# A change to a kernel

A Trainium2 kernel in Tile for eight cores. Each change is traced through the code before it is run; then its result is given, and at the end why.

## The inputs

From the reference program:

~~~python
D_MODEL = 1024
BATCH = 1
SEQ = 2048
DEPTH = 1
GLA_HEADS = 4
GLA_WIDTH = 512
GLA_DV = GLA_WIDTH // GLA_HEADS
GLA_DK = GLA_DV // 2
GLA_KEY = GLA_HEADS * GLA_DK
GATE_RANK = 16
GATE_NORMALIZER = 16.0
GLA_CHUNK = 64
SG_GROUPS = 4
SG_WIDTH = 512
SG_CH = SG_WIDTH // SG_GROUPS
SG_CHUNK = 128
MIX_WIDTH = GLA_WIDTH + SG_WIDTH
D_FF = -(-8 * D_MODEL // (3 * 256)) * 256
NORM_EPS = 1e-5
W_Q = GLA_KEY
W_K = GLA_KEY
W_V = GLA_WIDTH
W_GLR = GATE_RANK
W_GOUT = GLA_WIDTH
W_SU = SG_WIDTH
W_SV = SG_WIDTH
IN_COLS = W_Q + W_K + W_V + W_GLR + W_GOUT + W_SU + W_SV
SPLITS = (W_Q,
          W_Q + W_K,
          W_Q + W_K + W_V,
          W_Q + W_K + W_V + W_GLR,
          W_Q + W_K + W_V + W_GLR + W_GOUT,
          W_Q + W_K + W_V + W_GLR + W_GOUT + W_SU)
kernel_name = "gla_sgu_parallel_hybrid_block"
_first_inputs = setup_float32
_narrow_inputs = setup_float32
~~~

The reference program's inputs, by name, type and shape, before any split over the cores:

~~~text
x: bfloat16 [1, 2048, 1024]
norm1_w: bfloat16 [1, 1024]
w_in: bfloat16 [1, 1024, 2576]
w_gate_up: bfloat16 [1, 16, 256]
b_gate_up: bfloat16 [1, 256]
gla_norm_w: bfloat16 [1, 128]
sg_ln_w: bfloat16 [1, 4, 128]
sg_ln_b: bfloat16 [1, 4, 128]
sg_w_s: bfloat16 [1, 4, 128, 128]
sg_b_s: bfloat16 [1, 4, 128]
w_out: bfloat16 [1, 1024, 1024]
norm2_w: bfloat16 [1, 1024]
w_ffn_gate: bfloat16 [1, 1024, 2816]
w_ffn_up: bfloat16 [1, 1024, 2816]
w_ffn_down: bfloat16 [1, 2816, 1024]
final_norm_w: bfloat16 [1024]
~~~

## The kernel

This version passes the check below.

~~~python
import numpy as np
import ml_dtypes
import concourse.bass as bass
import concourse.tile as tile
from concourse import libnrt, mybir
BF = mybir.dt.bfloat16
F32 = mybir.dt.float32
ACT = mybir.ActivationFunctionType
ALU = mybir.AluOpType
ENG = mybir.EngineType
GROUPS = [list(range(8))]
P = 128
KD = 8
T = 256
NT = 2
FF = 2816
NF = FF // P
EPS = 1e-5
def input_shard_spec():
    return {"x": (None, ("core_a", "core_b", "hbm"), None)}
def _bf(a):
    return np.ascontiguousarray(a.astype(ml_dtypes.bfloat16))
def kernel(tc, ins, outs):
    nc = tc.nc
    out = outs[0]
    x = ins["x"]
    w_in = ins["w_in"]
    w_out = ins["w_out"]
    w_g = ins["w_ffn_gate"]
    w_u = ins["w_ffn_up"]
    w_d = ins["w_ffn_down"]
    V, S, G, PE = nc.vector, nc.scalar, nc.gpsimd, nc.tensor
    jj, ii = np.meshgrid(np.arange(P), np.arange(P), indexing="ij")
    smask_d = nc.inline_tensor(_bf(jj <= ii), name="smask")
    rr, qq = np.meshgrid(np.arange(8), np.arange(8), indexing="ij")
    rank_d = nc.inline_tensor((qq < rr).astype(np.float32), name="rankmask")
    from contextlib import ExitStack
    with ExitStack() as es:
        cp = es.enter_context(tc.sbuf_pool(name="cst", bufs=1))
        wp = es.enter_context(tc.sbuf_pool(name="wts", bufs=1))
        ap = es.enter_context(tc.sbuf_pool(name="act", bufs=1))
        sp = es.enter_context(tc.sbuf_pool(name="scr", bufs=2))
        gl_cm = tc.sbuf_pool(name="gla", bufs=1)
        gl = gl_cm.__enter__()
        ps = es.enter_context(tc.psum_pool(name="ps", bufs=1))
        def psum(name, tag="mm", bufs=4, dtype=F32, cols=512):
            return ps.tile([P, cols], dtype, name=name, tag=tag, bufs=bufs)
        def route(arm):
            r = arm.logical % 8
            dst = libnrt.logical_to_physical_core_id(arm.logical - r, arm.node_id_4)
            pa = libnrt.PhysicalAddress.from_phys(dst)
            return r, pa, libnrt.get_dma_mask_from_physical(arm.pa.phys, dst)
        def arrivals(arm):
            base = arm.logical - arm.logical % 8
            dst = arm.pa.phys
            return sum(
                bin(libnrt.get_dma_mask_from_physical(libnrt.logical_to_physical_core_id(base + r, arm.node_id_4), dst)).count("1")
                for r in range(1, 8))
        es.enter_context(tc.manual_schedule(engines={ENG.PE, ENG.SP, ENG.DVE, ENG.Activation, ENG.Pool}))
        warm = cp.tile([P, 512], BF, name="warm")
        V.memset(warm[:], 0.0)
        S.preload_act_table_set("natural_log_exp_and_others")
        ident = cp.tile([P, P], BF, name="ident")
        G.memset(ident[:], 0.0)
        G.affine_select(out=ident[:], in_=ident[:], compare_op=ALU.not_equal, fill=1.0, base=0, pattern=[[-1, P]], channel_multiplier=1)
        def small(eng, dst, src):
            eng.dma_start(out=dst, in_=src)
        x_sb = gl.tile([P, NT, 1024], BF, name="x_sb")
        veca = cp.tile([8, P], BF, name="veca")
        vecg = cp.tile([2, P], BF, name="vecg")
        wgu = cp.tile([16, 256], BF, name="wgu")
        nc.sync.dma_start(out=x_sb[:, 0, :], in_=x[0, 0:P, :])
        small(nc.scalar, veca[:], ins["norm1_w"][:, :].rearrange("o (k p) -> (o k) p", p=P))
        nc.sync.dma_start(out=x_sb[:, 1, :], in_=x[0, P:2 * P, :])
        small(nc.scalar, wgu[:], ins["w_gate_up"][0, :, :])
        small(nc.scalar, vecg[:], ins["b_gate_up"][:, :].rearrange("o (k p) -> (o k) p", p=P))
        def win_load(t_, lo, n):
            return nc.sync.dma_start(out=t_, in_=w_in[0, :, lo:lo + n].rearrange("(k p) c -> p k c", p=P))
        def wtile(name, n, tag, bufs):
            return wp.tile([P, KD, n], BF, name=name, tag=tag, bufs=bufs)
        wglr = wtile("wglr", 16, "wglr", 1)
        win_load(wglr[:], 1024, 16)
        wqk = wtile("wqk", 512, "wA", 5)
        win_load(wqk[:, :, 256:512], 256, 256)
        wv = wtile("wv", 512, "wA", 5)
        win_load(wv[:], 512, 512)
        win_load(wqk[:, :, 0:256], 0, 256)
        wsv = wtile("wsv", 512, "wA", 5)
        win_load(wsv[:], 2064, 512)
        wsu = wtile("wsu", 512, "wA", 5)
        vecb = cp.tile([17, P], BF, name="vecb")
        smask = cp.tile([P, P], BF, name="smask")
        ws = cp.tile([P, 4, P], BF, name="ws")
        bs_row = cp.tile([P, 512], BF, name="bs_row")
        lnb_bc = cp.tile([P, 512], BF, name="lnb_bc")
        lnw_bc = cp.tile([P, 512], BF, name="lnw_bc")
        rmask = cp.tile([P, 8], F32, name="rmask")
        pid = nc.sync.partition_id()
        small(nc.sync, smask[:], smask_d[:, :])
        small(nc.sync, rmask[:], rank_d[bass.ds(pid, 1), :].broadcast_to([P, 8]))
        epsc = cp.tile([P, 1], F32, name="epsc")
        V.memset(epsc[:], EPS)
        win_load(wsu[:, :, 0:256], 1552, 256)
        mhalf = cp.tile([P, 8], F32, name="mhalf")
        V.memset(mhalf[:], -0.5)
        G.memset(bs_row[:], 0.0)
        ones_r = cp.tile([P, P], BF, name="ones_r")
        V.memset(ones_r[:], 1.0)
        ones_c = cp.tile([P, 1], BF, name="ones_c")
        V.memset(ones_c[:], 1.0)
        ones_f = cp.tile([P, P], F32, name="ones_f")
        V.memset(ones_f[:], 1.0)
        qz = gl.tile([P, 2, 2, T], BF, name="qz")
        V.memset(qz[:], 0.0)
        qgz = gl.tile([P, 2, 2, T], BF, name="qgz")
        V.memset(qgz[:], 0.0)
        def mean_eps(tmp, ss, n, scale):
            V.tensor_scalar(tmp[0:ss.shape[0], 0:n], ss, scale, EPS, ALU.mult, ALU.add)
        def rsq(dst, tmp, n):
            G.tensor_tensor(dst, tmp[0:dst.shape[0], 0:n], mhalf[0:dst.shape[0], 0:n], ALU.pow)
        def rstd_of(dst, ss, n, scale):
            tmp = sp.tile([P, 8], F32, name="ms", tag="ms")
            mean_eps(tmp, ss, n, scale)
            rsq(dst, tmp, n)
        def diags(cols):
            out_ = []
            for t in range(NT):
                dg = sp.tile([P, P], F32, name="dg", tag="dg")
                V.tensor_scalar(dg[:], ident[:], cols[:, t:t + 1], None, ALU.mult)
                out_.append(dg)
            return out_
        def row_mm(r_ps, dgs):
            for t in range(NT):
                PE.matmul(r_ps[:, t * P:(t + 1) * P], ones_f[:], dgs[t][:], start=True, stop=True, skip_group_check=True)
        def feat(dst_ps, w, src, c0, j):
            for k in range(KD):
                PE.matmul(dst_ps[:, j * T:(j + 1) * T], w[:, k, c0:c0 + P], src[:, k, :], start=(k == 0), stop=(k == KD - 1))
        def tok(dst_ps, w, src, t):
            for k in range(KD):
                PE.matmul(dst_ps[:], src[:, k, t * P:(t + 1) * P], w[:, k, :], start=(k == 0), stop=(k == KD - 1))
        wm_ps = psum("wm_ps")
        for i in range(5):
            PE.matmul(wm_ps[:], warm[:, 0:P], warm[:], start=True, stop=True)
        vT = cp.tile([P, 32], F32, name="vT")
        nT = ap.tile([P, KD, T], BF, name="nT", tag="nT", bufs=1)
        xT = gl.tile([P, KD, T], BF, name="xT")
        ss1 = cp.tile([P, NT], F32, name="ss1")
        rs1 = cp.tile([P, NT], F32, name="rs1")
        va_ps = ps.tile([P, 1024], BF, name="va_ps", tag="mm", bufs=4)
        PE.transpose(va_ps[:, 0:8], veca[:], ident[0:8, 0:8])
        V.tensor_copy(vT[:, 0:8], va_ps[:, 0:8])
        pts = []
        for t in range(NT):
            if t == 0:
                pt = [ps.tile([P, 4, P], BF, name="xT_ps", tag="tr", bufs=2) for _ in range(2)]
                where = [(k // 4, k % 4) for k in range(KD)]
            else:
                pt = [ps.tile([P, 4, P], BF, name="xT_ps", tag="o", bufs=2) for _ in range(2)]
                pt.append(ps.tile([P, 4, P], BF, name="xT_ps", tag="mm", bufs=4))
                where = [(0, 0), (0, 1), (0, 2), (0, 3), (1, 0), (1, 1), (2, 0), (2, 1)]
            for k in range(KD):
                PE.transpose(pt[where[k][0]][:, where[k][1], :], x_sb[:, t, k * P:(k + 1) * P], ident[:])
            pts.append(pt)
            junk = sp.tile([P, 1024], BF, name="junk", tag="junk", bufs=1)
            S.activation(junk[:], x_sb[:, t, :], ACT.Square, accum_out=ss1[:, t:t + 1])
            if t == 1:
                ms1 = sp.tile([P, 8], F32, name="ms", tag="ms")
            for hf in range(2):
                ksl = slice(hf * 4, hf * 4 + 4)
                if t == 1 and hf == 1:
                    for k in range(4, 6):
                        S.activation(nT[:, k, P:T], pt[1][:, k - 4, :], ACT.Copy, scale=vT[:, k:k + 1])
                    mean_eps(ms1, ss1[:], 2, 1.0 / 1024)
                    rsq(rs1[:], ms1, 2)
                    for k in range(6, 8):
                        V.tensor_scalar(nT[:, k, P:T], pt[2][:, k - 6, :], vT[:, k:k + 1], None, ALU.mult)
                    continue
                V.tensor_tensor(nT[:, ksl, t * P:(t + 1) * P], pt[hf][:],
                                vT[:, hf * 4:hf * 4 + 4].unsqueeze(2).broadcast_to([P, 4, P]), ALU.mult)
            if t == 1:
                for i in range(10):
                    PE.matmul(wm_ps[:, 0:P], warm[:, 0:P], warm[:, 0:P], start=True, stop=True)
        for hf in range(2):
            S.copy(xT[:, hf * 4:hf * 4 + 4, 0:P], pts[0][hf][:])
        S.copy(xT[:, 6:8, P:T], pts[1][2][:, 0:2, :])
        S.copy(xT[:, 0:4, P:T], pts[1][0][:])
        S.copy(xT[:, 4:6, P:T], pts[1][1][:, 0:2, :])
        glr_ps = psum("glr_ps")
        for t in range(NT):
            for k in range(KD):
                PE.matmul(glr_ps[:, t * 16:(t + 1) * 16], nT[:, k, t * P:(t + 1) * P], wglr[:, k, :], start=(k == 0), stop=(k == KD - 1), skip_group_check=True)
        glt = gl.tile([P, NT, 16], BF, name="glt")
        V.tensor_tensor(glt[:], glr_ps[:, 0:32].rearrange("p (t c) -> p t c", t=NT), rs1[:].unsqueeze(2).broadcast_to([P, NT, 16]), ALU.mult)
        k_ps = psum("k_ps")
        for k in range(4):
            PE.matmul(k_ps[:, 0:T], wqk[:, k, 256:256 + P], nT[:, k, :], start=(k == 0), stop=False)
        vg_ps = ps.tile([P, 1024], BF, name="vg_ps", tag="mm", bufs=4)
        for t in range(NT):
            PE.transpose(vg_ps[0:16, 128 + t * P:128 + (t + 1) * P], glt[:, t, :], ident[:])
        PE.transpose(vg_ps[:, 0:2], vecg[:], ident[0:2, 0:2])
        glr = gl.tile([16, T], BF, name="glr")
        V.tensor_copy(glr[:], vg_ps[0:16, 128:128 + T])
        V.tensor_copy(vT[:, 8:10], vg_ps[:, 0:2])
        dg1 = diags(rs1)
        for k in range(4, KD):
            PE.matmul(k_ps[:, 0:T], wqk[:, k, 256:256 + P], nT[:, k, :], start=False, stop=(k == KD - 1))
        gk = [psum("gk_ps", tag="o", bufs=2) for m in range(2)]
        for m in range(2):
            PE.matmul(gk[m][:, 0:T], wgu[:, m * P:(m + 1) * P], glr[:], start=True, stop=True)
        r1_ps = psum("r1_ps")
        row_mm(r1_ps, dg1)
        R1 = gl.tile([P, T], F32, name="R1")
        V.tensor_copy(R1[:], r1_ps[:, 0:T])
        feat(k_ps, wqk, nT, 256 + P, 1)
        nTs = gl.tile([P, KD, T], BF, name="nTs")
        G.tensor_tensor(nTs[:], nT[:], R1[:].unsqueeze(1).broadcast_to([P, KD, T]), ALU.mult)
        R1b = R1[:].unsqueeze(1).broadcast_to([P, 2, T])
        za = gl.tile([P, 2, T], F32, name="za")
        zm = gl.tile([P, 2, T], F32, name="zm", tag="zm", bufs=1)
        B = gl.tile([P, 2, T], F32, name="B")
        bt = gl.tile([P, 3, 2], F32, name="bt")
        nbt = gl.tile([P, 2], F32, name="nbt")
        DD = gl.tile([P, 3, 2], F32, name="DD")
        ekt = gl.tile([P, 2, T], BF, name="ekt")
        ktot = gl.tile([P, 2, T], BF, name="ktot")
        k_sb = gl.tile([P, 2, T], BF, name="k_sb")
        v_sb = gl.tile([P, NT, 512], BF, name="v_sb")
        for m in range(2):
            S.activation(za[:, m, :], gk[m][:, 0:T], ACT.Abs, bias=vT[:, 8 + m:9 + m])
            S.activation(za[:, m, :], za[:, m, :], ACT.Exp, scale=-1.0)
            S.activation(za[:, m, :], za[:, m, :], ACT.Ln, bias=1.0)
            V.tensor_scalar(zm[:, m, :], gk[m][:, 0:T], vT[:, 8 + m:9 + m], 0.0, ALU.add, ALU.min)
        V.tensor_tensor(k_sb[:], k_ps[:].rearrange("p (m t) -> p m t", m=2), R1b, ALU.mult)
        for m in range(2):
            V.tensor_tensor_scan(B[:, m, :], zm[:, m, :], za[:, m, :], 0.0, ALU.add, ALU.subtract)
            V.tensor_scalar(bt[:, 0:3:2, m], B[:, m, P - 1:T:P], 1.0 / 16, None, ALU.mult)
            for t in range(NT):
                S.activation(ekt[:, m, t * P:(t + 1) * P], B[:, m, t * P:(t + 1) * P], ACT.Exp, scale=-1.0 / 16, bias=bt[:, 2 * t, m:m + 1])
        vps = []
        for t in range(NT):
            v_ps = psum("v_ps")
            tok(v_ps, wv, nT, t)
            vps.append(v_ps)
        V.tensor_scalar(v_sb[:, 0, :], vps[0][:], rs1[:, 0:1], None, ALU.mult)
        V.tensor_tensor(ktot[:, 0, :], k_sb[:, 0, :], ekt[:, 0, :], ALU.mult)
        V.tensor_tensor(bt[:, 1, :], bt[:, 2, :], bt[:, 0, :], ALU.subtract)
        S.activation(DD[:], bt[:], ACT.Exp)
        V.tensor_tensor(ktot[:, 1, :], k_sb[:, 1, :], ekt[:, 1, :], ALU.mult)
        S.activation(v_sb[:, 1, :], vps[1][:], ACT.Copy, scale=rs1[:, 1:2])
        kT = gl.tile([P, NT, 256], BF, name="kT")
        kt_ps = ps.tile([P, NT, 256], BF, name="kt_ps", tag="tr", bufs=2)
        for m in range(2):
            for t in range(NT):
                PE.transpose(kt_ps[:, t, m * P:(m + 1) * P], ktot[:, m, t * P:(t + 1) * P], ident[:])
        V.tensor_copy(kT[:], kt_ps[:])
        V.tensor_scalar(nbt[:], bt[:, 0, :], -1.0, None, ALU.mult)
        q_ps = psum("q_ps")
        feat(q_ps, wqk, nT, 0, 0)
        ut = [psum("ut_ps") for t in range(NT)]
        for t in range(NT):
            for m in range(2):
                for h in range(2):
                    hd = m * 2 + h
                    PE.matmul(ut[t][h * 64:(h + 1) * 64, m * P:(m + 1) * P], kT[:, t, hd * 64:(hd + 1) * 64], v_sb[:, t, hd * P:(hd + 1) * P],
                              start=True, stop=True, skip_group_check=True)
        u0 = gl.tile([P, 256], F32, name="u0")
        S.copy(u0[:], ut[0][:, 0:256])
        usend = gl.tile([P, 256], BF, name="usend")
        for m in range(2):
            ucopy = V.scalar_tensor_tensor(usend[:, m * P:(m + 1) * P], u0[:, m * P:(m + 1) * P], DD[:, 1, m:m + 1], ut[1][:, m * P:(m + 1) * P], ALU.mult, ALU.add)
        dsend = gl.tile([P, 2], F32, name="dsend")
        V.tensor_copy(dsend[:], DD[:, 2, :])
        urecv = gl.tile([P, 8, 256], BF, name="urecv")
        drecv = gl.tile([P, 8, 2], F32, name="drecv")
        with tc.collective(replica_groups=GROUPS, shared_outs=[urecv[:], drecv[:]], sems=2) as cc:
            inc = cc.remote_dma_broadcast_einops(urecv[:], usend[:], remote_sem=cc.sems[1], repeat="R p f -> S p R f")
            inc2 = cc.remote_dma_broadcast_einops(drecv[:], dsend[:], remote_sem=cc.sems[0], repeat="R p f -> S p R f")
            cc.wait_inc(cc.sems[0], inc2, acquire=[drecv[:]])
            cc.wait_inc(cc.sems[1], inc, acquire=[urecv[:]])
        held = win_load(wsu[:, :, 256:512], 1808, 256)
        tc.add_manual_dep(held.ins, ucopy.ins.name, mybir.DependencyInfo(mybir.DependencyClass.Sync, mybir.DependencyReason.DATA))
        small(nc.sync, lnw_bc[:], ins["sg_ln_w"][:, :, :].rearrange("o g c -> o (g c)").broadcast_to([P, 512]))
        small(nc.sync, lnb_bc[:], ins["sg_ln_b"][:, :, :].rearrange("o g c -> o (g c)").broadcast_to([P, 512]))
        small(nc.sync, vecb[0:8, :], ins["norm2_w"][:, :].rearrange("o (k p) -> (o k) p", p=P))
        small(nc.sync, vecb[8:9, :], ins["gla_norm_w"][:, :])
        small(nc.sync, vecb[9:17, :], ins["final_norm_w"][:].rearrange("(k p) -> k p", p=P))
        small(nc.sync, ws[:], ins["sg_w_s"][0, :, :, :].rearrange("g t s -> t g s"))
        small(nc.sync, bs_row[0:1, :], ins["sg_b_s"][:, :, :].rearrange("o g t -> o (g t)"))
        wgo = wtile("wgo", 512, "wA", 5)
        win_load(wgo[:], 1040, 512)
        wo = wp.tile([P, KD, 1024], BF, name="wo", tag="wo", bufs=1)
        for hf in (1, 0):
            nc.sync.dma_start(out=wo[:, hf * 4:hf * 4 + 4, :], in_=w_out[0, hf * 512:(hf + 1) * 512, :].rearrange("(k p) c -> p k c", p=P))
        fgroups = [(i * 512, 512) for i in range(5)] + [(2560, 256)]
        wgt, wut = [], []
        for gi, (lo, n) in enumerate(fgroups):
            for w, lst, nm in ((w_g, wgt, "wg"), (w_u, wut, "wu")):
                a = wtile(f"{nm}{gi}", 512, "wB", 6)[:, :, 0:n]
                nc.sync.dma_start(out=a, in_=w[0, :, lo:lo + n].rearrange("(k p) c -> p k c", p=P))
                lst.append(a)
        wdt = []
        for gi, (lo, n) in enumerate(fgroups):
            d = wp.tile([P, 4, 1024], BF, name=f"wd{gi}", tag="wA", bufs=5) if gi < 5 else wp.tile([P, KD, 1024], BF, name="wd5", tag="wo", bufs=1)
            nc.sync.dma_start(out=d[:, 0:n // P, :], in_=w_d[0, lo:lo + n, :].rearrange("(k p) c -> p k c", p=P))
            wdt.append(d)
        feat(q_ps, wqk, nT, P, 1)
        Bl = gl.tile([P, 2, 4, 64], F32, name="Bl", tag="zm", bufs=1)
        B4 = B[:].rearrange("p m (c j) -> p m c j", j=64)
        V.tensor_copy(Bl[:, :, 0, :], B4[:, :, 0, :])
        for m in range(2):
            V.tensor_tensor(Bl[:, m, 1:4, :], B4[:, m, 1:4, :], B4[:, m, 0:3, 63:64].broadcast_to([P, 3, 64]), ALU.subtract)
        Bl2 = Bl[:].rearrange("p m c j -> p m (c j)")
        en = gl.tile([P, 2, T], BF, name="en")
        S.activation(en[:], Bl2, ACT.Exp, scale=-1.0 / 16)
        ep = gl.tile([P, 2, T], BF, name="ep")
        S.activation(ep[:], Bl2, ACT.Exp, scale=1.0 / 16)
        eg = gl.tile([P, 2, T], BF, name="eg")
        S.activation(eg[:, :, 0:P], B[:, :, 0:P], ACT.Exp, scale=1.0 / 16)
        for m in range(2):
            S.activation(eg[:, m, P:T], B[:, m, P:T], ACT.Exp, scale=1.0 / 16, bias=nbt[:, m:m + 1])
        q_sb = gl.tile([P, 2, T], BF, name="q_sb")
        V.scalar_tensor_tensor(q_sb[:], q_ps[:].rearrange("p (m t) -> p m t", m=2), 0.125, R1b, ALU.mult, ALU.mult)
        kinv = gl.tile([P, 2, T], BF, name="kinv")
        V.tensor_tensor(kinv[:], k_sb[:], en[:], ALU.mult)
        kend = gl.tile([P, 4, P], BF, name="kend")
        kv4 = kinv[:].rearrange("p m (t c j) -> p (m t) c j", c=2, j=64)
        ep4 = ep[:].rearrange("p m (t c j) -> p (m t) c j", c=2, j=64)
        V.tensor_tensor(kend[:, :, 0:64], kv4[:, :, 0, :], ep4[:, :, 0, 63:64].broadcast_to([P, 4, 64]), ALU.mult)
        G.tensor_copy(kend[:, :, 64:P], kv4[:, :, 1, :])
        for h in range(2):
            hs = slice(h * 64, h * 64 + 64)
            V.tensor_tensor(qz[hs, h, :, :], q_sb[hs, :, :], ep[hs, :, :], ALU.mult)
        for h in range(2):
            hs = slice(h * 64, h * 64 + 64)
            G.tensor_tensor(qgz[hs, h, :, :], q_sb[hs, :, :], eg[hs, :, :], ALU.mult)
        Dm = gl.tile([P, 8, 2], F32, name="Dm")
        om = gl.tile([P, 8], F32, name="om")
        V.tensor_scalar(om[:], rmask[:], -1.0, 1.0, ALU.mult, ALU.add)
        Q = gl.tile([P, 8, 2], F32, name="Q")
        V.memset(Q[:, 6, :], 1.0)
        V.tensor_tensor(Dm[:], drecv[:], rmask[:].unsqueeze(2).broadcast_to([P, 8, 2]), ALU.mult)
        V.tensor_tensor(Dm[:], Dm[:], om[:].unsqueeze(2).broadcast_to([P, 8, 2]), ALU.add)
        for r in range(5, -1, -1):
            V.tensor_tensor(Q[:, r, :], Q[:, r + 1, :], Dm[:, r + 1, :], ALU.mult)
        W = gl.tile([P, 8, 2], F32, name="W")
        V.tensor_tensor(W[:, 0:7, :], Q[:, 0:7, :], rmask[:, 0:7].unsqueeze(2).broadcast_to([P, 7, 2]), ALU.mult)
        uw = gl.tile([P, 7, 256], BF, name="uw")
        for m, E in ((1, G), (0, V)):
            E.tensor_tensor(uw[:, :, m * P:(m + 1) * P], urecv[:, 0:7, m * P:(m + 1) * P], W[:, 0:7, m:m + 1].broadcast_to([P, 7, P]), ALU.mult)
        vh = gl.tile([P, NT, 512], BF, name="vh")
        vn = gl.tile([P, NT, 512], BF, name="vn")
        sT = gl.tile([P, NT, 4, P], BF, name="sT")
        svs = []
        for t in range(NT):
            sv_ps = psum("sv_ps")
            tok(sv_ps, wsv, nTs, t)
            sv = sp.tile([P, 512], BF, name="sv", tag="sv")
            S.activation(sv[:], sv_ps[:], ACT.Gelu)
            svs.append(sv)
        for t in range(NT):
            s_ps = psum("s_ps")
            for m in range(2):
                for h in range(2):
                    c0 = (m * 2 + h) * P
                    q0 = t * P
                    PE.matmul(s_ps[:, c0:c0 + 64], kinv[:, m, q0:q0 + P], qz[:, h, m, q0:q0 + 64], start=True, stop=True, skip_group_check=True)
                    PE.matmul(s_ps[:, c0 + 64:c0 + P], kend[:, m * 2 + t, :], qz[:, h, m, q0 + 64:q0 + P], start=True, stop=True, skip_group_check=True)
            V.tensor_tensor(sT[:, t, :, :], s_ps[:].rearrange("p (h i) -> p h i", h=4),
                            smask[:].unsqueeze(1).broadcast_to([P, 4, P]), ALU.mult)
        mvs, rss = [], []
        for t in range(NT):
            st6 = sp.tile([P, 4, 6], F32, name="st6", tag="st6")
            mv = sp.tile([P, 4, 2], F32, name="mv", tag="mv")
            for g in range(4):
                V.bn_stats(st6[:, g, :], svs[t][:, g * P:(g + 1) * P])
            for g in range(4):
                V.bn_aggr(mv[:, g, :], st6[:, g, :])
            rs = sp.tile([P, 4], F32, name="rs_ln", tag="rs_ln")
            rstd_of(rs[:], mv[:, :, 1], 4, 1.0)
            rss.append(rs)
            mvs.append(mv)
        su = gl.tile([P, 4, T], BF, name="su")
        su_pss = [psum("su_ps")]
        for i in range(2):
            feat(su_pss[0], wsu, nTs, i * P, i)
        si_ps = psum("si_ps")
        for r in range(7):
            PE.matmul(si_ps[:, 0:256], ident[:], uw[:, r, :], start=(r == 0), stop=(r == 6))
        sinb = gl.tile([P, NT, 256], BF, name="sinb")
        V.tensor_copy(sinb[:, 0, :], si_ps[:, 0:256])
        for m in range(2):
            ms_ = slice(m * P, (m + 1) * P)
            V.scalar_tensor_tensor(sinb[:, 1, ms_], si_ps[:, ms_], DD[:, 0, m:m + 1], u0[:, ms_], ALU.mult, ALU.add)
        vb_ps = ps.tile([P, 1024], BF, name="vb_ps", tag="tr", bufs=2)
        PE.transpose(vb_ps[:, 0:17], vecb[0:17, :], ident[0:17, 0:17])
        wt_ps = ps.tile([P, 4, P], BF, name="wt_ps", tag="tr", bufs=2)
        for g in range(4):
            PE.transpose(wt_ps[:, g, :], ws[:, g, :], ident[:])
        wsT = cp.tile([P, 4, P], BF, name="wsT")
        V.tensor_copy(vT[:, 10:27], vb_ps[:, 0:17])
        V.tensor_tensor(wsT[:], wt_ps[:], smask[:].unsqueeze(1).broadcast_to([P, 4, P]), ALU.mult)
        su_pss.append(psum("su_ps"))
        for i in range(2):
            feat(su_pss[1], wsu, nTs, (2 + i) * P, i)
        nbs = []
        for t in range(NT):
            nb = sp.tile([P, 4], F32, name="nb", tag="nb")
            V.scalar_tensor_tensor(nb[:], mvs[t][:, :, 0], -1.0, rss[t][:], ALU.mult, ALU.mult)
            nbs.append(nb)
        for g in range(4):
            V.tensor_scalar(vn[:, 0, g * P:(g + 1) * P], svs[0][:, g * P:(g + 1) * P], rss[0][:, g:g + 1], nbs[0][:, g:g + 1], ALU.mult, ALU.add)
        for j in range(2):
            S.activation(su[:, j * 2:j * 2 + 2, :], su_pss[j][:].rearrange("p (i t) -> p i t", i=2), ACT.Gelu)
        for g in range(4):
            S.activation(vn[:, 1, g * P:(g + 1) * P], svs[1][:, g * P:(g + 1) * P], ACT.Identity, scale=rss[1][:, g:g + 1], bias=nbs[1][:, g:g + 1])
        for t in range(NT):
            V.tensor_tensor(vn[:, t, :], vn[:, t, :], lnw_bc[:], ALU.mult)
            V.tensor_tensor(vh[:, t, :], vn[:, t, :], lnb_bc[:], ALU.add)
        sgo = gl.tile([P, NT, 512], BF, name="sgo")
        mixT = gl.tile([P, KD, T], BF, name="mixT")
        ops_ = [psum("o_ps", tag="o", bufs=2) for t in range(NT)]
        def o_mm(t):
            o_ps = ops_[t]
            for hd in range(4):
                m, h = hd // 2, hd % 2
                osl = o_ps[:, hd * P:(hd + 1) * P]
                PE.matmul(osl, sT[:, t, hd, :], v_sb[:, t, hd * P:(hd + 1) * P], start=(hd == 0), stop=False, skip_group_check=True)
                PE.matmul(osl, qgz[:, h, m, t * P:(t + 1) * P], sinb[:, t, m * P:(m + 1) * P], start=False, stop=(hd == 3), skip_group_check=True)
        def mix_mm(t):
            mx_ps = psum("mx_ps")
            PE.matmul(mx_ps[:], ones_r[:], bs_row[:], start=True, stop=False, skip_group_check=True)
            for g in range(4):
                gsl = slice(g * P, (g + 1) * P)
                PE.matmul(mx_ps[:, gsl], vh[:, t, gsl], wsT[:, g, :], start=False, stop=(g == 3), skip_group_check=True)
            V.tensor_tensor(mixT[:, 4:8, t * P:(t + 1) * P], mx_ps[:].rearrange("p (g t) -> p g t", g=4), su[:, :, t * P:(t + 1) * P], ALU.mult)
        ogs, dos, sos = [], [], []
        go_ps = [None, None]
        for t in range(NT):
            go_ps[t] = psum("go_ps")
            tok(go_ps[t], wgo, nTs, t)
            S.activation(sgo[:, t, :], go_ps[t][:], ACT.Silu)
            if t == 0:
                o_mm(0)
                o_mm(1)
                for u in range(NT):
                    so = sp.tile([P, 4], F32, name="so", tag="so")
                    jk = sp.tile([P, P], BF, name="jk", tag="jk")
                    for hd in range(4):
                        S.activation(jk[:], ops_[u][:, hd * P:(hd + 1) * P], ACT.Square, accum_out=so[:, hd:hd + 1])
                    sos.append(so)
                mix_mm(0)
                mix_mm(1)
        ros = []
        for t in range(NT):
            ro = sp.tile([P, 4], F32, name="ro", tag="ro")
            rstd_of(ro[:], sos[t][:], 4, 1.0 / P)
            ros.append(ro)
            if t == 0:
                og = sp.tile([P, 512], BF, name="og", tag="og")
                V.tensor_tensor(og[:], ops_[0][:], sgo[:, 0, :], ALU.mult)
                ogs.append(og)
        for t in range(NT):
            do = sp.tile([P, 4, P], BF, name="do", tag="do")
            V.tensor_tensor(do[:], ident[:].unsqueeze(1).broadcast_to([P, 4, P]), ros[t][:].unsqueeze(2).broadcast_to([P, 4, P]), ALU.mult)
            dos.append(do)
            if t == 0:
                og = sp.tile([P, 512], BF, name="og", tag="og")
                V.tensor_tensor(og[:], ops_[1][:], sgo[:, 1, :], ALU.mult)
                ogs.append(og)
        def normed_o(t):
            ot_ps = ps.tile([P, 4, P], F32, name="ot_ps", tag="tr", bufs=2)
            for hd in range(4):
                PE.matmul(ot_ps[:, hd, :], ogs[t][:, hd * P:(hd + 1) * P], dos[t][:, hd, :], start=True, stop=True, skip_group_check=True)
            V.tensor_scalar(mixT[:, 0:4, t * P:(t + 1) * P], ot_ps[:], vT[:, 18:19], None, ALU.mult)
        hps = []
        for ks in (range(4, 8), range(4)):
            for j in range(4):
                if ks[0] == 4:
                    hps.append(psum("h_ps"))
                    if j >= 2:
                        normed_o(j - 2)
                for i in range(2):
                    d0 = (j * 2 + i) * P
                    for k in ks:
                        PE.matmul(hps[j][:, i * T:(i + 1) * T], wo[:, k, d0:d0 + P], mixT[:, k, :], start=(k == 4 and i == 0), stop=(k == 3), skip_group_check=True)
        hT = ap.tile([P, KD, T], F32, name="hT")
        n2T = ap.tile([P, KD, T], BF, name="n2T", tag="nT", bufs=1)
        sq2 = gl.tile([P, KD, T], BF, name="sq2")
        for j in range(4):
            jsl = slice(j * 2, j * 2 + 2)
            V.tensor_tensor(hT[:, jsl, :], hps[j][:].rearrange("p (i t) -> p i t", i=2), xT[:, jsl, :], ALU.add)
            k = j * 2
            V.tensor_scalar(n2T[:, k, :], hT[:, k, :], vT[:, 10 + k:11 + k], None, ALU.mult)
            S.activation(n2T[:, k + 1, :], hT[:, k + 1, :], ACT.Copy, scale=vT[:, 11 + k:12 + k])
            S.activation(sq2[:, jsl, :], hT[:, jsl, :], ACT.Square)
        S.preload_act_table_set("silu_and_others")
        def gate_up(dst, w, fp, ks):
            for i in range(2):
                f = fp * 2 + i
                for k in ks:
                    PE.matmul(dst[:, i * T:(i + 1) * T], w[f // 4][:, k, (f % 4) * P:(f % 4) * P + P], n2T[:, k, :],
                              start=(k == 0 and i == 0), stop=(k == KD - 1), skip_group_check=True)
        ab = [(psum("a_ps"), psum("b_ps"))]
        for ks in (range(6), range(6, 8)):
            gate_up(ab[0][0], wgt, 0, ks)
            gate_up(ab[0][1], wut, 0, ks)
        ss2_ps = psum("ss2_ps", tag="tr", bufs=2)
        for t in range(NT):
            for k in range(KD):
                PE.matmul(ss2_ps[:, t:t + 1], sq2[:, k, t * P:(t + 1) * P], ones_c[:], start=(k == 0), stop=(k == KD - 1), skip_group_check=True)
        rs2 = cp.tile([P, NT], F32, name="rs2")
        rstd_of(rs2[:], ss2_ps[:, 0:NT], 2, 1.0 / 1024)
        dg2 = diags(rs2)
        gl_cm.__exit__(None, None, None)
        fp_ = es.enter_context(tc.sbuf_pool(name="ffn", bufs=1, reuse_waits="tile"))
        gT = fp_.tile([P, NF, T], BF, name="gT")
        dfw = fp_.tile([P, KD, P], BF, name="dfw")
        R2 = fp_.tile([P, T], F32, name="R2")
        R2b = R2[:].unsqueeze(1).broadcast_to([P, 2, T])
        ev = [fp_.tile([P, 7, 1024], BF, name=f"every{i}") for i in range(2)]
        e2 = fp_.tile([P, 7, 512], BF, name="every2")
        finu = fp_.tile([48, 768], BF, name="finu")
        for k in range(KD):
            G.tensor_scalar(dfw[:, k, :], ident[:], vT[:, 19 + k:20 + k], None, ALU.mult)
        for e in (*ev, e2):
            G.memset(e[:], 0.0)
        yhs = [fp_.tile([P, KD, P], BF, name=f"yh{i}") for i in range(2)]
        sqfs = [fp_.tile([P, KD, P], BF, name=f"sqf{i}") for i in range(2)]
        for i in range(2):
            G.memset(yhs[i][:], 0.0)
            G.memset(sqfs[i][:], 0.0)
        r2_ps = psum("r2_ps", tag="tr", bufs=2)
        for fp in range(NF // 2):
            if fp:
                ab.append((psum("a_ps"), psum("b_ps")))
                gate_up(ab[fp][0], wgt, fp, range(KD))
                if fp == 1:
                    row_mm(r2_ps, dg2)
                    V.tensor_copy(R2[:], r2_ps[:, 0:T])
                gate_up(ab[fp][1], wut, fp, range(KD))
            a_ps, b_ps = ab[fp]
            if fp == 0:
                continue
            for q in ((0, 1) if fp == 1 else (fp,)):
                a_ps, b_ps = ab[q]
                ar = fp_.tile([P, 2, T], F32, name="ar", tag="ar", bufs=2)
                V.tensor_tensor(ar[:], a_ps[:].rearrange("p (i t) -> p i t", i=2), R2b, ALU.mult)
                sl = fp_.tile([P, 2, T], BF, name="sl", tag="sl", bufs=2)
                S.activation(sl[:], ar[:], ACT.Silu)
                br = fp_.tile([P, 2, T], F32, name="br", tag="br", bufs=2)
                V.tensor_tensor(br[:], b_ps[:].rearrange("p (i t) -> p i t", i=2), R2b, ALU.mult)
                V.tensor_tensor(gT[:, q * 2:q * 2 + 2, :], br[:], sl[:], ALU.mult)
        S.preload_act_table_set("sqrt_and_others")
        pieces = [(0, 96), (96, 64), (160, 48), (208, 48)]
        with tc.collective(replica_groups=GROUPS, shared_outs=[e[:] for e in (*ev, e2)], sems=5) as cc:
            class Piece:
                def __init__(self, pi):
                    self.pi = pi
                    self.lo, self.n = pieces[pi]
                    self.y = [psum("y_ps", tag="o", bufs=2) for _ in range(2)] + [psum("y_ps")]
                    self.yh = yhs[pi % 2]
                    self.sq = sqfs[pi % 2]
                    self.last = pi == len(pieces) - 1
                    self.ss = None
                def ysl(self, d):
                    return self.y[d % 3][:, (d // 3) * P:(d // 3) * P + self.n]
                def mm(self, d, fs):
                    for f in fs:
                        PE.matmul(self.ysl(d), wdt[f // 4][:, f % 4, d * P:(d + 1) * P], gT[:, f, self.lo:self.lo + self.n],
                                  start=(f == 0 and d < 3), stop=(f == NF - 1), skip_group_check=True)
                def evac(self, d):
                    n = self.n
                    V.tensor_tensor(self.yh[:, d, 0:n], self.ysl(d), hT[:, d, self.lo:self.lo + n], ALU.add)
                    V.tensor_tensor(self.sq[:, d, 0:n], self.yh[:, d, 0:n], self.yh[:, d, 0:n], ALU.mult)
                def fold(self, d):
                    if self.ss is None:
                        self.ss = psum("ss_ps", tag="tr", bufs=2)
                        self.fins = [psum("fin_ps") for _ in range(3 if self.last else 2)]
                        self.fin = fp_.tile([P, 1024], BF, name="fin", tag="fin", bufs=2)
                    PE.matmul(self.ss[:, 0:1], self.sq[:, d, :], ones_c[:], start=(d == 0), stop=(d == KD - 1), skip_group_check=True)
                    bank, col = (2, d - 6) if self.last and d >= 6 else (d // 4, d % 4)
                    PE.matmul(self.fins[bank][:, col * P:(col + 1) * P], self.yh[:, d, :], dfw[:, d, :], start=True, stop=True, skip_group_check=True)
                    if self.last and d == 3:
                        S.copy(finu[:, 0:512], self.fins[0][0:self.n, :])
                    if self.last and d == 5:
                        S.copy(finu[:, 512:768], self.fins[1][0:self.n, 0:256])
                def finish(self):
                    n, pi, lo = self.n, self.pi, self.lo
                    rsf = fp_.tile([P, 1], F32, name="rsf", tag="rsf", bufs=2)
                    fin = self.fin
                    S.activation(rsf[0:n, :], self.ss[0:n, 0:1], ACT.Sqrt, scale=1.0 / 1024, bias=epsc[0:n, :])
                    V.reciprocal(rsf[0:n, :], rsf[0:n, :])
                    if self.last:
                        V.tensor_scalar(fin[0:n, 0:512], finu[:, 0:512], rsf[0:n, :], None, ALU.mult)
                        S.activation(fin[0:n, 768:1024], self.fins[2][0:n, 0:256], ACT.Copy, scale=rsf[0:n, :])
                        V.tensor_scalar(fin[0:n, 512:768], finu[:, 512:768], rsf[0:n, :], None, ALU.mult)
                        land = [(e2[0:n], fin[0:n, 0:512], slice(0, 512)), (e2[n:2 * n], fin[0:n, 512:1024], slice(512, 1024))]
                    else:
                        S.activation(fin[0:n, 0:512], self.fins[0][0:n, :], ACT.Copy, scale=rsf[0:n, :])
                        S.activation(fin[0:n, 512:1024], self.fins[1][0:n, :], ACT.Copy, scale=rsf[0:n, :])
                        r0 = (0, 0, 64)[pi]
                        land = [(ev[(pi + 1) // 2][r0:r0 + n], fin[0:n, :], slice(0, 1024))]
                    for arm in tc.SwitchCoreId([ENG.Pool], n=128):
                        r, pa, mask = route(arm)
                        if r == 0:
                            cc.wait_entry_barrier(synchronizes=[a for a, _, _ in land])
                            for i, (a, _, _) in enumerate(land):
                                cc.wait_inc(cc.sems[pi + i], arrivals(arm), acquire=[a])
                        else:
                            for i, (a, f, _) in enumerate(land):
                                cc.remote_dma(a[:, r - 1, :], f, remote_sem=cc.sems[pi + i],
                                              pid=pa.pnc, routing_id=pa.rid, dma_engine_mask=mask)
                    orow = out[0].rearrange("(r t) c -> t r c", r=8)[lo:lo + n]
                    nc.sync.dma_start(out=orow[:, 0, :], in_=fin[0:n, :])
                    for (a, _, cs), q in zip(land, (nc.sync, nc.scalar)):
                        q.dma_start(out=orow[:, 1:8, cs], in_=a)
            prev = None
            for pi in range(len(pieces)):
                pc = Piece(pi)
                if pi == 0:
                    for d in range(2):
                        pc.mm(d, range(NF - 2))
                for d in range(KD):
                    pc.mm(d, range(NF - 2, NF) if pi == 0 and d < 2 else range(NF))
                    pc.evac(d)
                    if prev is not None and d == 0:
                        prev.fold(KD - 2)
                        prev.fold(KD - 1)
                        prev.finish()
                    if d >= 2:
                        pc.fold(d - 2)
                prev = pc
            prev.fold(KD - 2)
            prev.fold(KD - 1)
            prev.finish()
~~~

## The check

Each version is built for the chip and then run in the instruction-level simulator with its race detector on. The run must end, and the outputs must be finite and agree with the reference within bounds. A version can fail by a data race, a semaphore race, a deadlock, NaN or inf, wrong values, a read of memory that it has not written, or a refusal by the build. The simulator fills memory that was never written with NaN and refuses most reads of bytes that still belong to an earlier tile. Tile gives a tile its slot at its first write; tiles of one tag take their slots in the order in which the code first writes them, while other ready work may be reordered; a deadlock over slots is found when the kernel is built.

## Change 1, to the kernel above

~~~diff
--- before.py
+++ after.py
@@ -69,9 +69,10 @@
         veca = cp.tile([8, P], BF, name="veca")
         vecg = cp.tile([2, P], BF, name="vecg")
         wgu = cp.tile([16, 256], BF, name="wgu")
-        nc.sync.dma_start(out=x_sb[:, 0, :], in_=x[0, 0:P, :])
+        nc.sync.dma_start(out=x_sb[:, 0, 0:512], in_=x[0, 0:P, 0:512])
         small(nc.scalar, veca[:], ins["norm1_w"][:, :].rearrange("o (k p) -> (o k) p", p=P))
-        nc.sync.dma_start(out=x_sb[:, 1, :], in_=x[0, P:2 * P, :])
+        nc.sync.dma_start(out=x_sb[:, 0, 512:1024], in_=x[0, 0:P, 512:1024])
+        nc.scalar.dma_start(out=x_sb[:, 1, :], in_=x[0, P:2 * P, :])
         small(nc.scalar, wgu[:], ins["w_gate_up"][0, :, :])
         small(nc.scalar, vecg[:], ins["b_gate_up"][:, :].rearrange("o (k p) -> (o k) p", p=P))
         def win_load(t_, lo, n):
@@ -79,9 +80,9 @@
         def wtile(name, n, tag, bufs):
             return wp.tile([P, KD, n], BF, name=name, tag=tag, bufs=bufs)
         wglr = wtile("wglr", 16, "wglr", 1)
-        win_load(wglr[:], 1024, 16)
         wqk = wtile("wqk", 512, "wA", 5)
         win_load(wqk[:, :, 256:512], 256, 256)
+        win_load(wglr[:], 1024, 16)
         wv = wtile("wv", 512, "wA", 5)
         win_load(wv[:], 512, 512)
         win_load(wqk[:, :, 0:256], 0, 256)
@@ -91,7 +92,7 @@
         vecb = cp.tile([17, P], BF, name="vecb")
         smask = cp.tile([P, P], BF, name="smask")
         ws = cp.tile([P, 4, P], BF, name="ws")
-        bs_row = cp.tile([P, 512], BF, name="bs_row")
+        bs_bc = cp.tile([P, 512], BF, name="bs_bc")
         lnb_bc = cp.tile([P, 512], BF, name="lnb_bc")
         lnw_bc = cp.tile([P, 512], BF, name="lnw_bc")
         rmask = cp.tile([P, 8], F32, name="rmask")
@@ -103,9 +104,6 @@
         win_load(wsu[:, :, 0:256], 1552, 256)
         mhalf = cp.tile([P, 8], F32, name="mhalf")
         V.memset(mhalf[:], -0.5)
-        G.memset(bs_row[:], 0.0)
-        ones_r = cp.tile([P, P], BF, name="ones_r")
-        V.memset(ones_r[:], 1.0)
         ones_c = cp.tile([P, 1], BF, name="ones_c")
         V.memset(ones_c[:], 1.0)
         ones_f = cp.tile([P, P], F32, name="ones_f")
@@ -185,15 +183,16 @@
         S.copy(xT[:, 6:8, P:T], pts[1][2][:, 0:2, :])
         S.copy(xT[:, 0:4, P:T], pts[1][0][:])
         S.copy(xT[:, 4:6, P:T], pts[1][1][:, 0:2, :])
+        k_ps = psum("k_ps")
+        feat(k_ps, wqk, nT, 256, 0)
         glr_ps = psum("glr_ps")
         for t in range(NT):
             for k in range(KD):
                 PE.matmul(glr_ps[:, t * 16:(t + 1) * 16], nT[:, k, t * P:(t + 1) * P], wglr[:, k, :], start=(k == 0), stop=(k == KD - 1), skip_group_check=True)
         glt = gl.tile([P, NT, 16], BF, name="glt")
         V.tensor_tensor(glt[:], glr_ps[:, 0:32].rearrange("p (t c) -> p t c", t=NT), rs1[:].unsqueeze(2).broadcast_to([P, NT, 16]), ALU.mult)
-        k_ps = psum("k_ps")
         for k in range(4):
-            PE.matmul(k_ps[:, 0:T], wqk[:, k, 256:256 + P], nT[:, k, :], start=(k == 0), stop=False)
+            PE.matmul(k_ps[:, T:2 * T], wqk[:, k, 256 + P:512], nT[:, k, :], start=(k == 0), stop=False)
         vg_ps = ps.tile([P, 1024], BF, name="vg_ps", tag="mm", bufs=4)
         for t in range(NT):
             PE.transpose(vg_ps[0:16, 128 + t * P:128 + (t + 1) * P], glt[:, t, :], ident[:])
@@ -203,7 +202,7 @@
         V.tensor_copy(vT[:, 8:10], vg_ps[:, 0:2])
         dg1 = diags(rs1)
         for k in range(4, KD):
-            PE.matmul(k_ps[:, 0:T], wqk[:, k, 256:256 + P], nT[:, k, :], start=False, stop=(k == KD - 1))
+            PE.matmul(k_ps[:, T:2 * T], wqk[:, k, 256 + P:512], nT[:, k, :], start=False, stop=(k == KD - 1))
         gk = [psum("gk_ps", tag="o", bufs=2) for m in range(2)]
         for m in range(2):
             PE.matmul(gk[m][:, 0:T], wgu[:, m * P:(m + 1) * P], glr[:], start=True, stop=True)
@@ -211,7 +210,6 @@
         row_mm(r1_ps, dg1)
         R1 = gl.tile([P, T], F32, name="R1")
         V.tensor_copy(R1[:], r1_ps[:, 0:T])
-        feat(k_ps, wqk, nT, 256 + P, 1)
         nTs = gl.tile([P, KD, T], BF, name="nTs")
         G.tensor_tensor(nTs[:], nT[:], R1[:].unsqueeze(1).broadcast_to([P, KD, T]), ALU.mult)
         R1b = R1[:].unsqueeze(1).broadcast_to([P, 2, T])
@@ -247,6 +245,8 @@
         S.activation(DD[:], bt[:], ACT.Exp)
         V.tensor_tensor(ktot[:, 1, :], k_sb[:, 1, :], ekt[:, 1, :], ALU.mult)
         S.activation(v_sb[:, 1, :], vps[1][:], ACT.Copy, scale=rs1[:, 1:2])
+        q_ps = psum("q_ps")
+        feat(q_ps, wqk, nT, 0, 0)
         kT = gl.tile([P, NT, 256], BF, name="kT")
         kt_ps = ps.tile([P, NT, 256], BF, name="kt_ps", tag="tr", bufs=2)
         for m in range(2):
@@ -254,8 +254,7 @@
                 PE.transpose(kt_ps[:, t, m * P:(m + 1) * P], ktot[:, m, t * P:(t + 1) * P], ident[:])
         V.tensor_copy(kT[:], kt_ps[:])
         V.tensor_scalar(nbt[:], bt[:, 0, :], -1.0, None, ALU.mult)
-        q_ps = psum("q_ps")
-        feat(q_ps, wqk, nT, 0, 0)
+        feat(q_ps, wqk, nT, P, 1)
         ut = [psum("ut_ps") for t in range(NT)]
         for t in range(NT):
             for m in range(2):
@@ -285,7 +284,7 @@
         small(nc.sync, vecb[8:9, :], ins["gla_norm_w"][:, :])
         small(nc.sync, vecb[9:17, :], ins["final_norm_w"][:].rearrange("(k p) -> k p", p=P))
         small(nc.sync, ws[:], ins["sg_w_s"][0, :, :, :].rearrange("g t s -> t g s"))
-        small(nc.sync, bs_row[0:1, :], ins["sg_b_s"][:, :, :].rearrange("o g t -> o (g t)"))
+        small(nc.sync, bs_bc[:], ins["sg_b_s"][:, :, :].rearrange("o g t -> o (g t)").broadcast_to([P, 512]))
         wgo = wtile("wgo", 512, "wA", 5)
         win_load(wgo[:], 1040, 512)
         wo = wp.tile([P, KD, 1024], BF, name="wo", tag="wo", bufs=1)
@@ -303,7 +302,6 @@
             d = wp.tile([P, 4, 1024], BF, name=f"wd{gi}", tag="wA", bufs=5) if gi < 5 else wp.tile([P, KD, 1024], BF, name="wd5", tag="wo", bufs=1)
             nc.sync.dma_start(out=d[:, 0:n // P, :], in_=w_d[0, lo:lo + n, :].rearrange("(k p) c -> p k c", p=P))
             wdt.append(d)
-        feat(q_ps, wqk, nT, P, 1)
         Bl = gl.tile([P, 2, 4, 64], F32, name="Bl", tag="zm", bufs=1)
         B4 = B[:].rearrange("p m (c j) -> p m c j", j=64)
         V.tensor_copy(Bl[:, :, 0, :], B4[:, :, 0, :])
@@ -428,11 +426,12 @@
                 PE.matmul(osl, qgz[:, h, m, t * P:(t + 1) * P], sinb[:, t, m * P:(m + 1) * P], start=False, stop=(hd == 3), skip_group_check=True)
         def mix_mm(t):
             mx_ps = psum("mx_ps")
-            PE.matmul(mx_ps[:], ones_r[:], bs_row[:], start=True, stop=False, skip_group_check=True)
             for g in range(4):
                 gsl = slice(g * P, (g + 1) * P)
-                PE.matmul(mx_ps[:, gsl], vh[:, t, gsl], wsT[:, g, :], start=False, stop=(g == 3), skip_group_check=True)
-            V.tensor_tensor(mixT[:, 4:8, t * P:(t + 1) * P], mx_ps[:].rearrange("p (g t) -> p g t", g=4), su[:, :, t * P:(t + 1) * P], ALU.mult)
+                PE.matmul(mx_ps[:, gsl], vh[:, t, gsl], wsT[:, g, :], start=True, stop=True, skip_group_check=True)
+            mb = sp.tile([P, 512], BF, name="mb", tag="mb")
+            V.tensor_tensor(mb[:], mx_ps[:], bs_bc[:], ALU.add)
+            V.tensor_tensor(mixT[:, 4:8, t * P:(t + 1) * P], mb[:].rearrange("p (g t) -> p g t", g=4), su[:, :, t * P:(t + 1) * P], ALU.mult)
         ogs, dos, sos = [], [], []
         go_ps = [None, None]
         for t in range(NT):
@@ -519,16 +518,18 @@
         R2b = R2[:].unsqueeze(1).broadcast_to([P, 2, T])
         ev = [fp_.tile([P, 7, 1024], BF, name=f"every{i}") for i in range(2)]
         e2 = fp_.tile([P, 7, 512], BF, name="every2")
-        finu = fp_.tile([48, 768], BF, name="finu")
+        finu = fp_.tile([52, 768], BF, name="finu")
         for k in range(KD):
             G.tensor_scalar(dfw[:, k, :], ident[:], vT[:, 19 + k:20 + k], None, ALU.mult)
         for e in (*ev, e2):
             G.memset(e[:], 0.0)
         yhs = [fp_.tile([P, KD, P], BF, name=f"yh{i}") for i in range(2)]
-        sqfs = [fp_.tile([P, KD, P], BF, name=f"sqf{i}") for i in range(2)]
+        sqfs = [fp_.tile([P, 2, P], F32, name=f"sqf{i}") for i in range(2)]
+        accs = [fp_.tile([P, P], F32, name=f"acc{i}") for i in range(2)]
         for i in range(2):
             G.memset(yhs[i][:], 0.0)
             G.memset(sqfs[i][:], 0.0)
+            G.memset(accs[i][:], 0.0)
         r2_ps = psum("r2_ps", tag="tr", bufs=2)
         for fp in range(NF // 2):
             if fp:
@@ -551,15 +552,15 @@
                 V.tensor_tensor(br[:], b_ps[:].rearrange("p (i t) -> p i t", i=2), R2b, ALU.mult)
                 V.tensor_tensor(gT[:, q * 2:q * 2 + 2, :], br[:], sl[:], ALU.mult)
         S.preload_act_table_set("sqrt_and_others")
-        pieces = [(0, 96), (96, 64), (160, 48), (208, 48)]
-        with tc.collective(replica_groups=GROUPS, shared_outs=[e[:] for e in (*ev, e2)], sems=5) as cc:
+        pieces = [(0, 128), (128, 76), (204, 52)]
+        with tc.collective(replica_groups=GROUPS, shared_outs=[e[:] for e in (*ev, e2)], sems=4) as cc:
             class Piece:
                 def __init__(self, pi):
                     self.pi = pi
                     self.lo, self.n = pieces[pi]
                     self.y = [psum("y_ps", tag="o", bufs=2) for _ in range(2)] + [psum("y_ps")]
                     self.yh = yhs[pi % 2]
-                    self.sq = sqfs[pi % 2]
+                    self.sq, self.acc = sqfs[pi % 2], accs[pi % 2]
                     self.last = pi == len(pieces) - 1
                     self.ss = None
                 def ysl(self, d):
@@ -571,13 +572,23 @@
                 def evac(self, d):
                     n = self.n
                     V.tensor_tensor(self.yh[:, d, 0:n], self.ysl(d), hT[:, d, self.lo:self.lo + n], ALU.add)
-                    V.tensor_tensor(self.sq[:, d, 0:n], self.yh[:, d, 0:n], self.yh[:, d, 0:n], ALU.mult)
+                    last = d == KD - 1
+                    sq = self.sq[:, 1 if last else d % 2, 0:n]
+                    if d == 0:
+                        V.tensor_tensor(self.acc[:, 0:n], self.yh[:, d, 0:n], self.yh[:, d, 0:n], ALU.mult)
+                        return
+                    V.tensor_tensor(sq, self.yh[:, d, 0:n], self.yh[:, d, 0:n], ALU.mult)
+                    if not last:
+                        V.tensor_tensor(self.acc[:, 0:n], self.acc[:, 0:n], sq, ALU.add)
                 def fold(self, d):
                     if self.ss is None:
                         self.ss = psum("ss_ps", tag="tr", bufs=2)
                         self.fins = [psum("fin_ps") for _ in range(3 if self.last else 2)]
                         self.fin = fp_.tile([P, 1024], BF, name="fin", tag="fin", bufs=2)
-                    PE.matmul(self.ss[:, 0:1], self.sq[:, d, :], ones_c[:], start=(d == 0), stop=(d == KD - 1), skip_group_check=True)
+                    if d == KD - 2:
+                        PE.matmul(self.ss[:, 0:1], self.acc[:], ones_f[:, 0:1], start=True, stop=False, skip_group_check=True)
+                    if d == KD - 1:
+                        PE.matmul(self.ss[:, 0:1], self.sq[:, 1, :], ones_f[:, 0:1], start=False, stop=True, skip_group_check=True)
                     bank, col = (2, d - 6) if self.last and d >= 6 else (d // 4, d % 4)
                     PE.matmul(self.fins[bank][:, col * P:(col + 1) * P], self.yh[:, d, :], dfw[:, d, :], start=True, stop=True, skip_group_check=True)
                     if self.last and d == 3:
@@ -598,8 +609,7 @@
                     else:
                         S.activation(fin[0:n, 0:512], self.fins[0][0:n, :], ACT.Copy, scale=rsf[0:n, :])
                         S.activation(fin[0:n, 512:1024], self.fins[1][0:n, :], ACT.Copy, scale=rsf[0:n, :])
-                        r0 = (0, 0, 64)[pi]
-                        land = [(ev[(pi + 1) // 2][r0:r0 + n], fin[0:n, :], slice(0, 1024))]
+                        land = [(ev[pi][0:n], fin[0:n, :], slice(0, 1024))]
                     for arm in tc.SwitchCoreId([ENG.Pool], n=128):
                         r, pa, mask = route(arm)
                         if r == 0:
~~~

### Trace

1. The hunks, in order.
   - x loads: `x_sb[:, 0]` becomes two sync DMAs of 512 columns; `x_sb[:, 1]` moves to the scalar queue.
   - `win_load(wglr)` moves behind the first `wqk` load.
   - `bs_row` [P,512] becomes `bs_bc`, same size; `ones_r` and two memsets go.
   - `k_ps` (tag mm) is first written before `glr_ps`; its first half is whole, its second half is split 4+4.
   - `q_ps` is first written before the `kt_ps` transposes; both halves precede `ut`.
   - `bs_bc` is loaded by a broadcast DMA.
   - `mix_mm`: no bias matmul, four `start=True` groups, new tile `mb` [P,512] BF in `sp` (bufs=2).
   - ffn pool: `finu` 52 rows; `sqfs` [P,2,P] F32; new `accs` [P,P] F32, two.
   - Pieces become 128/76/52; sems 5 to 4; the squares accumulate on VectorE in `acc`; landing is `ev[pi][0:n]`.

2. x loads. Columns 0:512 and 512:1024 cover row block 0; rows P:2P cover block 1. All three come before the transposes and the Square that read them, and Tile derives those waits. Closed.

3. k/glr order on tag mm, four slots. First writes run wm_ps, va_ps, xT_ps (t=1), k_ps, glr_ps, vg_ps, r1_ps. The fifth, `glr_ps`, needs one of the four gone; the last writer of `wm_ps` is the ten warm matmuls, earlier on PE. `vg_ps` needs one more gone; `va_ps` is read by `V.tensor_copy(vT[:, 0:8], ...)`, earlier. `r1_ps` needs one more gone; the readers of `pt[2]` are the k=6,7 `tensor_scalar` and `S.copy(xT[:, 6:8, P:T]...)`, both depending only on earlier work. No cycle.

4. Does the second half of `k_ps` destroy the first? Its k=0 `start=True` clears the bank's bits, not its data, and columns 0:T are already stopped. The later matmuls (k=1..7) touch T:2T only, whose bits k=0 set; the interleaved transposes go to `vg_ps`, another bank. Weight columns `256 + P:512` number 128. The values are unchanged.

5. `q_ps`. v_ps 0 and 1 can take the slots of `glr_ps` and `vg_ps`; `q_ps` takes that of `r1_ps`, freed by the R1 copy. The two `ut` tiles follow with `k_ps` (read by k_sb) and a `v_ps` (read by v_sb) freed. Those reads are written before `kT` on V and S and depend on nothing later on PE. Columns 0:256 of `wqk` are loaded by `win_load(wqk[:, :, 0:256], 0, 256)` before. It holds.

6. Bias. Formerly ones.T @ bs_row gave bs[g,t] on every partition, since only row 0 was nonzero. Now `bs_bc` carries the same 512 values on each partition. `V.tensor_tensor(mb[:], mx_ps[:], bs_bc[:], ALU.add)` has one PSUM input, which is legal, and a bf16 SBUF output. One extra bf16 rounding precedes a result that is stored as bf16 anyway. The four groups each start and stop on disjoint columns, so a bit clear loses nothing. No reader of `ones_r` or `bs_row` remains.

7. Squares. d=0 writes `acc`; d=1..6 write `sq` slot d%2 and add; d=7 writes slot 1 and does not add. Slot 1 was last read by the d=5 add, earlier on V. Fold(6) multiplies `acc` with start, fold(7) multiplies slot 1 without start into the same column. The sum covers d=0..7 once. Both operands are F32, as in `row_mm`. Fold(6) and fold(7) of piece 0 are issued after piece 1's evac(0), but that writes `accs[1]`. Piece 2 reuses `accs[0]` with n=52, leaving finite old columns 52:128, which `self.ss[0:n]` never reads. The memsets cover first use.

8. Landing. Sums: 128+76+52=256. Last piece: `e2[0:52]` and `e2[52:104]`, fed by `fin` halves; `finu` has 52 rows. Semaphore indices pi+i are 0, 1, 2 and 3, so four suffice. y columns reach (7//3)*128+128=384, within a bank. How `remote_dma` spreads 76 or 52 rows is not printed.

9. Space: does the pool growth fit? Per partition, 32-byte rounding, with the ffn pool live in place of `gl`.
   - cst: warm 1024, ident, veca, vecg 768, wgu 512, vecb and smask 512, ws, bs_bc, lnb, lnw 4096, rmask, epsc, mhalf 96, ones_c 32, ones_f 512, vT 128, ss1 and rs1 64, wsT 1024, rs2 32: 8,800 (9,056 before, with ones_r).
   - wts: wglr 256, wA 5×8192=40,960, wo 16,384, wB 6×8192=49,152: 106,752.
   - act: nT 4,096, hT 8,192: 12,288.
   - scr: ms 64, dg 1024, junk 2048, sv 2048, st6 192, mv, rs_ln, nb, so, ro 320, jk 512, og 2048, do 2048: 10,304; with mb 2×1024: 12,352.
   - ffn: gT 11,264, dfw 2,048, R2 1,024, ev 28,672, e2 7,168, finu 1,536, yh 4,096, sqf 2×1024=2,048, acc 1,024, ar 4,096, sl 2,048, br 4,096, fin 4,096, rsf 64: 73,280 (74,304 before).

   After: 8,800+106,752+12,288+12,352+73,280 = 213,472. Before: 9,056+106,752+12,288+10,304+74,304 = 212,704.

10. The limit. The Trainium skill's SBUF page gives 224 KiB active less 16 KiB of descriptor scratch, about 208 KiB, which is 212,992 bytes. The old kernel fits with 288 bytes to spare; the new one is 480 over. Does rounding explain it away? Dropping all padding of the small tiles (epsc 28, ones_c 30, ss1, rs1 and rs2 72, rs_ln, nb, so and ro 128, rsf 56) saves 314, leaving 213,158, still over. Can `mb` overlap something? `sp` is entered on `es` and lives to the end, and `mb` is a tag of its own, so its 2,048 bytes stay reserved under the ffn pool. The savings, 256 from `ones_r` and 1,024 net from the squares, do not cover them. With `gl` live instead the total is about 205,700, so only the ffn phase overflows.

11. Weighing. Dataflow, PSUM slots, semaphores and shapes all close. The one fault is the 768-byte growth into 288 bytes of room, certain on every schedule if the page's approximate 208 KiB is the allocator's exact figure. The forecast is a refusal for space at the ffn pool; the remaining doubt is that exact limit.

Verdict before the run: the build refuses it (chance of passing: 27 in 100).

### Result

The version was refused by the build.

~~~text
ValueError: Not enough space for pool "ffn" with 71.5625 kb per partition, max_allocated=0 in MemoryType.SB. There was 70.9375 kb per partition left
Pool allocated at kernel.py:581
~~~

## Trying a fix

Steps 9 and 10 found it: the message's 71.5625 kb is the ffn total of 73,280 bytes, and 70.9375 kb leaves 72,640, so 640 bytes lack. `mb` holds 2,048 in `sp`; one buffer frees 1,024, and V already uses both copies in order.

~~~diff
--- before.py
+++ after.py
@@ -430,5 +430,5 @@
                 gsl = slice(g * P, (g + 1) * P)
                 PE.matmul(mx_ps[:, gsl], vh[:, t, gsl], wsT[:, g, :], start=True, stop=True, skip_group_check=True)
-            mb = sp.tile([P, 512], BF, name="mb", tag="mb")
+            mb = sp.tile([P, 512], BF, name="mb", tag="mb", bufs=1)
             V.tensor_tensor(mb[:], mx_ps[:], bs_bc[:], ALU.add)
             V.tensor_tensor(mixT[:, 4:8, t * P:(t + 1) * P], mb[:].rearrange("p (g t) -> p g t", g=4), su[:, :, t * P:(t + 1) * P], ALU.mult)
~~~

The room for ffn rises from 72,640 to 73,664 bytes against 73,280 needed, 384 to spare. The second `mb` is first written after the first was read, both on V, so one slot makes no cycle. The build stopped before anything ran, so a fault in the 76-row and 52-row sends, the reordered PSUM tiles or the F32 squares could still show; steps 3 to 8 support most of them. Chance of passing: 80 in 100.

The patched version passed the check.

The pass confirms that giving `mb` one slot makes the ffn pool fit, and that the hunks kept in place pass together; the patched version was not run on a chip. No run tested one of those hunks alone. The patch cures the fault for the check and adds no order between engines, since V alone writes and reads each `mb`. It gives up only the second buffer. Placing `mb` in `gl`, still open there, would also free `sp`, but was not run.

## Why change 1 failed

The rule, from the message, is that a pool must fit in the bytes that the open pools leave. `sp` is entered on `es`, so each of its tags keeps all its slots to the kernel's end, also after `gl_cm.__exit__(None, None, None)`. Before the change there was no `mb`: the bias came through the `ones_r` matmul, and ffn had 128 bytes to spare, by working back from the message.

On a chip. The build refuses this version, so no program exists and nothing reaches a chip.

The trace in hindsight. The forecast was right. Steps 9 and 10 decided it, and step 9's ffn sum is exact.

Step 10 has two false numbers. "the new one is 480 over": the message gives 640. "288 bytes to spare": it was 128, by working back from the message. Step 11 repeats the second as "288 bytes of room". The listed tiles of the other pools recount to 140,192, as in step 9. Against 212,992 that leaves 72,800, but the message's figure is 160 bytes lower, and no printed line accounts for those bytes.

Step 10 took the limit from an approximate 208 KiB. The result settles that doubt, since the shortfall is real. The refused build ran nothing of steps 2 to 8; the patched version carries those hunks and passed, which supports them together.

To carry over. When a change adds a tile under a new tag to a pool, multiply its bytes by `bufs` and set that, less the savings elsewhere, against the room left wherever the pools open together come closest to the limit, which may be at a pool opened later. One buffer is enough where a single engine writes and reads each tile in turn, and an existing tag of the same shape whose tiles live at other times costs no space.
